# A change to a kernel

A Trainium2 kernel in Tile. Each change is traced through the code before it is run; then its result is given, and at the end why.

## The inputs

From the reference program:

~~~python
D_MODEL = 1024
BATCH = 1
SEQ = 512
DEPTH = 1
HEAD_DIM = 64
N_HEADS_MOBA = 8
N_HEADS_SB = 8
WIDTH_MOBA = N_HEADS_MOBA * HEAD_DIM
WIDTH_SB = N_HEADS_SB * HEAD_DIM
MOBA_BLOCK = 256
MOBA_TOPK = 3
MOBA_Q_CHUNK = 16
SB_Q_BLOCK = 128
REL_BUCKETS = 32
REL_MAX_DIST = 128
NORM_EPS = 1e-6
NEG_INF = -1e30
PROJ_SPLITS = [WIDTH_MOBA] * 4 + [WIDTH_SB] * 4 + [D_MODEL] * 2
IN_WIDTH = sum(PROJ_SPLITS)
SPLIT_POINTS = [int(c) for c in np.cumsum(PROJ_SPLITS)[:-1]]
kernel_name = "hybrid_moba_stickbreaking_block"
_drawn_inputs = setup_inputs
def setup_inputs(seed: int = 0) -> dict:
    key = jax.random.key(seed)
    ks = jax.random.split(key, 10)
    f32 = jnp.float32
    x = jax.random.normal(ks[0], (BATCH, SEQ, D_MODEL), f32)
    norm_w = 1.0 + 0.02 * jax.random.normal(ks[1], (DEPTH, D_MODEL), f32)
    w_in = jax.random.normal(ks[2], (DEPTH, D_MODEL, IN_WIDTH), f32) * D_MODEL ** -0.5
    merge_gate_b = 0.01 * jax.random.normal(ks[3], (DEPTH, 2 * D_MODEL), f32)
    q_norm_w = 1.0 + 0.02 * jax.random.normal(ks[4], (DEPTH, HEAD_DIM), f32)
    k_norm_w = 1.0 + 0.02 * jax.random.normal(ks[5], (DEPTH, HEAD_DIM), f32)
    rel_bias = 0.2 * jax.random.normal(ks[6], (N_HEADS_MOBA, REL_BUCKETS), f32)
    w_up_moba = jax.random.normal(ks[7], (DEPTH, WIDTH_MOBA, D_MODEL), f32) * WIDTH_MOBA ** -0.5
    w_up_sb = jax.random.normal(ks[8], (DEPTH, WIDTH_SB, D_MODEL), f32) * WIDTH_SB ** -0.5
    w_out = jax.random.normal(ks[9], (DEPTH, D_MODEL, D_MODEL), f32) * D_MODEL ** -0.5
    return {"x": x, "norm_w": norm_w, "w_in": w_in, "merge_gate_b": merge_gate_b,
            "q_norm_w": q_norm_w, "k_norm_w": k_norm_w, "rel_bias": rel_bias,
            "w_up_moba": w_up_moba, "w_up_sb": w_up_sb, "w_out": w_out}
def setup_inputs(seed=0):
    import zlib
    import numpy as np
    out = dict(_drawn_inputs(seed))
    spreads = {}
    factors = {'norm_w': 7.659,
     'merge_gate_b': 42.633,
     'q_norm_w': 8.0,
     'k_norm_w': 8.0,
     'rel_bias': 6.823}
    for name, (base, spread) in spreads.items():
        noise = np.random.default_rng([zlib.crc32(name.encode()), seed]).standard_normal(out[name].shape)
        drawn = base * np.exp(spread * noise) if base else spread * noise
        out[name] = __import__('jax').numpy.asarray(drawn.astype(out[name].dtype))
    for name, factor in factors.items():
        out[name] = (out[name] * factor).astype(out[name].dtype)
    return out
~~~

## The kernel

This version passes the check below. Parts that the changes do not touch are left out, as marked.

~~~python
from contextlib import ExitStack, nullcontext
import numpy as np
import concourse.bass as bass
import concourse.tile as tile
from concourse import mybir
from concourse._compat import with_exitstack
F32 = mybir.dt.float32
F32R = mybir.dt.float32r
BF16 = mybir.dt.bfloat16
AF = mybir.ActivationFunctionType
ALU = mybir.AluOpType
AX = mybir.AxisListType
P = 128
S = 512
HS = S // 2
D = 1024
KT = D // P
NT = S // P
H = 8
HD = 64
BUCKETS = 32
MAX_DIST = 128
EPS = 1e-6
BIG = 1e30
TW = S + P
SM = 32
WARM = 9
BLK = [0, 4, 7, 9, 10]
PQ = BLK[-1] * 32
TERMS = {"T1": ("11", "12"), "T2": ("22", "T1"), "T3": ("22", "12"), "T4": ("21", "T2")}
BLOCKS = [b + h for b in ("11", "21", "12", "22") for h in "ab"]
OUT = [b + h for b in ("11", "21", "T2", "T1", "T3", "22", "T4") for h in "ab"]
# ... lines 33 to 47 stand in the diff
    V, A, G, T = nc.vector, nc.scalar, nc.gpsimd, nc.tensor
    PSUM = bass.MemoryType.PSUM
    cp = ctx.enter_context(tc.tile_pool(name="cp", bufs=1))
    wp = ctx.enter_context(tc.tile_pool(name="wp", bufs=3))
    xp = ctx.enter_context(tc.tile_pool(name="xp", bufs=8))
    vp = ctx.enter_context(tc.tile_pool(name="vp", bufs=8))
    gp = ctx.enter_context(tc.tile_pool(name="gp", bufs=30))
    tp = ctx.enter_context(tc.tile_pool(name="tp", bufs=4))
    dp = ctx.enter_context(tc.tile_pool(name="dp", bufs=1, space=bass.MemoryType.DRAM))
    pp = ctx.enter_context(tc.tile_pool(name="pp", bufs=2, space=PSUM))
    BANKS = {"pj": 2, "s": 6}
    def bank(tag, name):
        return pp.tile([P, S], F32, tag=tag, bufs=BANKS[tag], name=name)
    def slot(name, dt=F32):
        return gp.tile([P, S], dt, tag="g", name=name)
    x0 = cp.tile([P, SM + S], F32, name="x0")
    raw0 = wp.tile([P, 1024], F32, tag="wr", bufs=3, name="wr0")
    nc.sync.dma_start(x0[:, :SM + P], xT[:, :SM + P])
    nc.scalar.dma_start(raw0[:, :S], w[0][:, :S])
    warm = tp.tile([P, P], BF16, tag="sx", bufs=2, name="warm")
    V.memset(warm, 0.0)
    half = cp.tile([P, NT], F32, name="half")
    G.memset(half, -0.5)
    spare = cp.tile([P, NT], F32, name="spare")
    A.activation(spare, half, AF.Copy)
    e_dr = dp.tile([H, TW], F32, name="e_dr")
    rb = cp.tile([H, BUCKETS], F32, name="rb")
    sm = x0[:, :SM]
    nw, mb, qw, kw = sm[:, 0:8], sm[:, 8:24], sm[:, 24:25], sm[:, 25:26]
# ... lines 77 to 102 stand in the diff
            for n in range(2):
                for name in names:
                    if n == 0:
                        sums[name] = vp.tile([P, H // 2, 2, P], F32, tag="v", name=name).rearrange("p a b d -> p (a b d)")
                    blk = TERMS[name[:2]][n]
                    src = sums[blk + name[2]] if blk[0] == "T" else w[WO + BLOCKS.index(blk + name[2])]
                    nc.gpsimd.dma_start(sums[name], src, **({"accum_op": ALU.add} if n else {}))
    count = [0]
    def load_w():
        while len(ahead) < 3 and count[0] < len(stream):
            ahead.append(fetch_w(count[0]))
            count[0] += 1
        return ahead.pop(0)
    def fetch_w(c):
        cuts = ((0, 512), (512, 1024)) if c < 2 else ((0, 1024),)
        item = stream[c]
# ... lines 119 to 125 stand in the diff
                    raw_x(2 * c)
                if a or c:
                    nc.sync.dma_start(raw[:, a:b], src[:, a:b])
                if a == 0 and c < 4:
                    for k in (0, 1) if c == 0 else (2 * c + 1,):
                        raw_x(k)
        hi = wp.tile([P, 1024], F32R, tag="wh", name=f"wh{c}")
        lo = wp.tile([P, 1024], F32R, tag="wl", name=f"wl{c}")
        if c == 0:
            low[c] = load_x(0)
        for a, b in cuts:
            A.activation(hi[:, a:b], raw[:, a:b], AF.Copy)
            with tc.issue_after(low[0]) if c == 0 else nullcontext():
                low[c] = V.tensor_tensor(lo[:, a:b], raw[:, a:b], hi[:, a:b].bitcast(F32), op=ALU.subtract).ins
        return hi, lo
    xH, xL = [], []
    xraw = {}
    def raw_x(k):
# ... lines 144 to 146 left out
        else:
            xraw[k] = slot(f"xr{k}")
# ... lines 149 to 151 left out
    def load_x(k):
        raw = xraw[k]
        h = xp.tile([P, S], F32R, tag="xh", name=f"xh{k}")
        l = xp.tile([P, S], F32R, tag="xl", name=f"xl{k}")
        if k == 0:
            for cs in (slice(0, P), slice(P, S)):
                V.tensor_scalar(h[:, cs], raw[:, cs], nw[:, k:k + 1], None, op0=ALU.mult)
        else:
            A.activation(h, raw, AF.Copy, scale=nw[:, k:k + 1])
        last = V.scalar_tensor_tensor(l, raw, nw[:, k:k + 1], h.bitcast(F32), op0=ALU.mult, op1=ALU.subtract)
# ... lines 162 to 168 left out
    GROUPS = (("s", "s", "s", "s"), ("s", "s", "pj", "pj"))
    end, guard = [None], [None]
    def mm3(ps, aH, aL, bH, bL, start, stop, on=False):
        with tc.issue_after(guard[0]) if guard[0] and start else nullcontext():
            T.matmul(ps, aH, bL, start=start, stop=False, skip_group_check=on)
        T.matmul(ps, aL, bH, start=False, stop=False, skip_group_check=on)
        end[0] = T.matmul(ps, aH, bH, start=False, stop=stop, skip_group_check=on).ins
    def section_tc(group, name, first=False, hooks=None):
        ps = [bank(GROUPS[group][t], f"{name}{t}") for t in range(NT)]
        for c in range(4):
            hi, lo = load_w()
            if first:
                for k in (2 * c, 2 * c + 1)[c == 0:]:
                    load_x(k)
            if first and c == 0:
                opening(ps, hi, lo)
            for kk, t in steps(c) if not first or c else ():
                k = 2 * c + kk
                cs = slice(kk * S, (kk + 1) * S)
                ts = slice(t * P, (t + 1) * P)
                mm3(ps[t], xH[k][:, ts], xL[k][:, ts], hi[:, cs], lo[:, cs], k == 0, k == KT - 1)
            if hooks and c in hooks:
                hooks[c]()
        return ps
    def section_k(hooks):
        psr = bank("pj", "psR")
        ps = [bank(GROUPS[1][t], f"ka{t}") for t in range(NT)]
        w_of = [load_w()]
        for c in range(4):
            tiles = ((0, range(3)), (1, range(3)), (0, (3,)), (1, (3,))) if c == 0 else ((c, range(NT)),) if c > 1 else ()
            for n, (cc, ts_of) in enumerate(tiles):
# ... lines 200 to 212 stand in the diff
        for k in range(2):
            for n, (x, y) in enumerate(((xH, hi), (xL, hi), (xH, lo))):
                for t in range(NT):
                    T.matmul(ps[t], x[k][:, t * P:(t + 1) * P], y[:, k * S:(k + 1) * S],
                             start=(k == 0 and n == 0), stop=False)
    def steps(c, n=NT):
        if c == 3:
            return [(kk, i) for i in range(n) for kk in range(2)]
        return [(kk, i) for kk in range(2) for i in range(n)]
    last = {}
    ss = cp.tile([P, 2, NT], F32, name="ss")
    r = cp.tile([P, NT], F32, name="r")
    ms = cp.tile([P, NT], F32, name="ms")
    ones = cp.tile([P, P], F32R, name="ones")
    spare_ones = cp.tile([P, P], F32, name="spare_ones")
    G.memset(spare_ones, 1.0)
    A.activation(ones, spare_ones, AF.Copy)
    def row_norm():
        for t in range(NT):
            for m in range(2):
                xn = slot(f"xn{t}{m}")
                nc.sync.dma_start(xn, x[t * P:(t + 1) * P, m * S:(m + 1) * S])
                A.activation(xn, xn, AF.Square, accum_out=ss[:, m, t:t + 1])
        with tc.issue_after(last["table"]):
            G.tensor_tensor(ms, ss[:, 0, :], ss[:, 1, :], op=ALU.add)
        G.tensor_scalar(ms, ms, 1.0 / D, EPS, op0=ALU.mult, op1=ALU.add)
        G.tensor_tensor(r, ms, half, op=ALU.pow)
    begin = cp.tile([P, S], F32, name="begin")
    G.memset(begin, 0.0)
    G.affine_select(out=begin, in_=begin, pattern=[[-1, S]], compare_op=ALU.not_equal, fill=1.0, base=S - P - 1,
                    channel_multiplier=1)
    oms = [cp.tile([P, n + 1], F32, name=f"om{n}{i}") for i, n in enumerate((P, 2 * P, S, S))]
    for om in oms:
        G.memset(om[:, om.shape[1] - 1:], 1.0)
    e_sb = cp.tile([H, TW], F32, name="e_sb")
    G.memset(e_sb, BIG)
    def bias_table():
        for b, m, n in _t5_runs():
            last["table"] = G.tensor_scalar(e_sb[:, m:m + n], rb[:, b:b + 1].to_broadcast([H, n]), -1.0, 1.0,
# ... lines 252 to 258 stand in the diff
    V.tensor_tensor(rr[1], r, rr[0].bitcast(F32), op=ALU.subtract)
    diag = [slot(f"diag{n}", F32R) for n in range(2)]
    eye = begin[:, S - P - 1:S - 1]
    V.tensor_tensor(diag[0].rearrange("p (t q) -> p t q", t=NT), eye.unsqueeze(1).to_broadcast([P, NT, P]),
                    rr[0].bitcast(F32).unsqueeze(2).to_broadcast([P, NT, P]), op=ALU.mult)
    for t in range(NT):
        A.activation(diag[1][:, t * P:(t + 1) * P], eye, AF.Copy, scale=rr[1][:, t:t + 1])
    def spread_rows(ps):
        T.matmul(ps, ones, diag[1], start=True, stop=False)
        T.matmul(ps, ones, diag[0], start=False, stop=True)
        A.activation(R, ps, AF.Copy)
    def normalize(k):
        raw = xraw[k]
        V.scalar_tensor_tensor(raw, raw, nw[:, k:k + 1], R, op0=ALU.mult, op1=ALU.mult)
        A.activation(xH[k], raw, AF.Copy)
        V.tensor_tensor(xL[k], raw, xH[k].bitcast(F32), op=ALU.subtract)
    mixed = {}
    def mix_x(k):
        a, b = xraw[k], xraw[k + 4]
        left, right = slice(0, HS), slice(HS, S)
        V.tensor_tensor(b[:, right], a[:, right], b[:, right], op=ALU.subtract)
        V.tensor_tensor(a[:, right], a[:, left], a[:, right], op=ALU.subtract)
        V.tensor_tensor(a[:, left], b[:, right], a[:, left], op=ALU.subtract)
        V.tensor_tensor(b[:, left], b[:, left], a[:, left], op=ALU.add)
        h = tp.tile([P, 4 * PQ], F32R, tag="pt", bufs=4, name=f"mx{k}")
        if k < 2:
            l = tp.tile([P, 4 * PQ], F32R, tag="turned", bufs=2, name=f"ml{k}")
            l = [l[:, n * S:(n + 1) * S] for n in range(2)]
        else:
            l = [tp.tile([P, S], F32R, tag=("p3", "sx")[n], bufs=2, name=f"ml{k}{n}") for n in range(2)]
        for n, raw in enumerate((a, b)):
            hi, lo = h[:, n * S:(n + 1) * S], l[n]
            A.activation(hi, raw, AF.Copy)
            V.tensor_tensor(lo, raw, hi.bitcast(F32), op=ALU.subtract)
            for cs, name in ((left, ("S2", "S4")[n]), (right, ("S3", "S1")[n])):
                mixed[name, k] = hi[:, cs], lo[:, cs]
# ... lines 295 to 298 left out
    def blocks(a):
        return a.rearrange("p (i t) -> p i t", t=P)
    def mirror(a):
        return blocks(a)[:, :, ::-1]
    def head_norm(ps, name, after=None, behind=None):
        st = tp.tile([P, NT, H], F32, tag="st", bufs=2, name=f"{name}st")
        for t in range(NT):
            sq = tp.tile([P, S], F32, tag="sx", bufs=2, name=f"{name}sq{t}")
            A.activation(sq, ps[t], AF.Square)
            V.reduce_sum(st[:, t, :], sq.rearrange("p (h d) -> p h d", h=H), axis=AX.X)
            with tc.issue_after(after) if after else nullcontext():
                G.tensor_scalar(st[:, t, :], st[:, t, :], ms[:, t:t + 1], None, op0=ALU.add)
            last[name] = after = G.tensor_tensor(st[:, t, :], st[:, t, :], half[:, :1].to_broadcast([P, H]),
                                                 op=ALU.pow).ins
            if behind and t in behind:
                after = behind[t](after)
        return st
    def head_rows(ps, name, st):
        rows = []
        for t in range(NT):
            n = slot(f"{name}n{t}")
            V.tensor_tensor(n.rearrange("p (h d) -> p h d", h=H), ps[t].rearrange("p (h d) -> p h d", h=H),
# ... lines 321 to 331 stand in the diff
            tr = vp.tile([P, H // 2, 2, P], F32, tag="v", name=f"{name}t{half}")
            tr = tr.rearrange("p a b d -> p (a b d)").rearrange("p (k i r) -> p k i r", k=8, i=NT)
            for i in range(NT):
                V.transpose(tr[:, :, i, :], rows[i][:, half * 256:(half + 1) * 256].rearrange("p (k c) -> p k c", k=8))
            for a in range(4):
                nc.sync.dma_start(bass.AP(tensor=dr.tensor, offset=dr.offset + half * 256 * S + a * P,
                                          ap=[[S, 32], [32 * S, 8], [1, P]]),
                                  tr[a * 32:(a + 1) * 32].rearrange("c k i r -> c k (i r)"))
        return dr
    def fetch(dr, name):
        res = []
        for p in range(H // 2):
            res.append(slot(f"{name}T{p}"))
            with tc.issue_after(summed[-1]):
                nc.gpsimd.dma_start(res[p], dr[p * P:(p + 1) * P, :])
# ... lines 347 to 369 stand in the diff
        with tc.issue_after(low[count[0] - 2]):
            rows = head_rows(ps, name, st[name])
        flipped[name] = flip(rows, name)
    flipped, raws = {}, {}
# ... lines 374 to 381 stand in the diff
                                                   spread(ps_qa, "qa"))})
    home = ["s"]
    def chunk_ct(name):
        hi, lo = load_w()
        ps = bank(home[0], name)
        for k in range(KT):
            ks = slice(k * P, (k + 1) * P)
            mm3(ps, hi[:, ks], lo[:, ks], xH[k], xL[k], k == 0, k == KT - 1)
        return ps
    def scores(br, p, q, k, res):
        (qh, ql), (kh, kl) = q[p], k[p]
        for grp in ((3,), (2,), (1, 0)):
            ps = [bank("s", f"s{br}{2 * p + b}{grp[0]}") for b in range(2)]
            c = 0
            for i in grp:
                n = (i + 1) * P
                for m, (x, y) in enumerate(((qh, kl), (ql, kh), (qh, kh))):
                    for b in range(2):
                        o = slice(b * HD, (b + 1) * HD)
                        T.matmul(ps[b][:, c:c + n], x[o, i * P:(i + 1) * P], y[o, :n], start=m == 0, stop=m == 2)
                for b in range(2):
                    res[2 * p + b][i] = ps[b][:, c:c + n]
                c += n
    def softmax(h, sc, rows, bias, tiles):
        for i in tiles:
            n = (i + 1) * P
            p = tp.tile([P, n], F32, tag=f"p{i}", bufs=2, name=f"pa{h}{i}")
            m = tp.tile([P, 3], F32, tag="m", bufs=8, name=f"m{h}{i}")
            V.tensor_tensor_reduce(p, sc[i], bias[:, S - n:], scale=1.0, scalar=3e38, op0=ALU.add,
# ... lines 411 to 417 stand in the diff
        for i in tiles:
            n = (i + 1) * P
            z = sc[i]
            om = oms[i]
            e = om.shape[1]
            with tc.issue_after(evicted[-1]):
                A.activation(om[:, e - 1 - n:e - 1], z, AF.Sigmoid, scale=-1.0)
            p = tp.tile([P, n], F32, tag=f"p{i}", bufs=2, name=f"pb{h}{i}")
            A.activation(p, z, AF.Sigmoid)
            sx = tp.tile([P, S], F32, tag="sx", bufs=2, name=f"sx{h}{i}")
            V.tensor_tensor_scan(sx[:, n - 1::-1] if n == S else sx[:, :n][:, ::-1], om[:, e - n:][:, ::-1],
                                 begin[:, S - n:][:, ::-1], 0.0, op0=ALU.mult, op1=ALU.add)
            V.tensor_tensor(p, p, sx[:, :n], op=ALU.mult)
            rows[i] = p
    def turn(br, h, rows):
        turned = tp.tile([P, 4, BLK[-1], 32], F32, tag="turned", bufs=2, name=f"turned{br}{h}")
        for i in (3, 2, 1, 0):
            for j in range(0, i + 1, 2):
                n = min(2, i + 1 - j)
                step = (BLK[j + 1] - 1 - BLK[j]) if n == 2 else 1
                at = BLK[j] + i - j
                V.transpose(turned[:, :, at:at + (n - 1) * step + 1:step, :].rearrange("p q j r -> p j q r"),
                            rows[i][:, j * P:(j + n) * P].rearrange("p (j q c) -> p j q c", j=n, q=4))
        return turned
    def put(br, h, turned):
        dr = dp.tile([P, 4 * PQ], F32, tag="pd", bufs=4, name=f"pd{br}{h}")
# ... lines 444 to 448 left out
    def get(br, h, dr):
        pt = tp.tile([P, 4 * PQ], F32, tag="pt", bufs=4, name=f"pt{br}{h}")
        nc.scalar.dma_start(pt, dr)
        return pt
    ocol = {}
    def weighted(tag, br, p, vv, pts):
        po = bank(tag, f"po{br}{p}")
        for j in reversed(range(NT)):
            for b in range(2):
                o, c = slice(b * HD, (b + 1) * HD), (2 * p + b) * HD
                src = pts[b].rearrange("p (a n) -> p a n", a=4)[:, :, BLK[j] * 32:BLK[j + 1] * 32]
                with tc.issue_after(end[0]):
                    guard[0] = T.matmul(po[o, :].rearrange("p (a n) -> p a n", a=4)[:, :, j * 32:],
                                        vv[j][:, c:c + HD], src, start=j == NT - 1, stop=j == 0,
                                        skip_group_check=True).ins
        ocol[br, p] = u = slot(f"o{br}{p}")
# ... lines 465 to 480 stand in the diff
        g = slot(f"gl{i}")
        evicted.append(A.activation(g, ps, AF.Sigmoid, bias=mb[:, i:i + 1]).ins)
        gates[i] = g
    for i, word in enumerate(FRONT):
        f_g(int(word.split(":")[1]))
        if i == 0:
            norm(ps_ka, "ka", after=summed[0])
# ... lines 488 to 494 stand in the diff
        elif i == 3:
            spread(ps_ka, "ka")
            mix_x(3)
# ... lines 498 to 504 stand in the diff
            for kk, t in ([(kk, t) for kk in range(2) for t in range(2)] if c == 0 else
                          [(kk, t) for t in range(2) for kk in range(2)]):
# ... lines 507 to 521 stand in the diff
            A.activation(v_of["a"][t], X[t], AF.Copy)
        product(Y, s4, True)
        top = [slot(f"vb{t}") for t in range(2)]
        for t in range(2):
            A.activation(top[t], Y[t], AF.Copy)
# ... lines 527 to 538 stand in the diff
        Y = [bank("s", f"vw{t}") for t in range(2)]
        product(Y, s1, True)
        for t in range(2):
# ... lines 542 to 552 stand in the diff
        oH[br, p] = slot(f"oh{br}{p}", F32R)
        oL[br, p] = slot(f"ol{br}{p}", F32R)
        A.activation(oH[br, p], u, AF.Copy)
# ... lines 556 to 579 stand in the diff
        yL.append(xp.tile([P, S], F32R, tag="xl", name=f"yl{n}"))
        part(yH[n], yL[n], g, slice(0, HS))
    def part(hi, lo, raw, cs, at=None):
        at = at or cs
        A.activation(hi[:, at], raw[:, cs], AF.Copy)
        V.tensor_tensor(lo[:, at], raw[:, cs], hi[:, at].bitcast(F32), op=ALU.subtract)
    def sums_21(k):
        d, a, b = gates[k], gates[8 + k], gates[12 + k]
        V.tensor_tensor(d[:, :HS], a[:, :HS], a[:, HS:], op=ALU.subtract)
        V.tensor_tensor(a[:, HS:], a[:, HS:], b[:, HS:], op=ALU.subtract)
        V.tensor_tensor(a[:, :HS], a[:, HS:], a[:, :HS], op=ALU.subtract)
        sH.append(slot(f"sh{k}", F32R))
        sL.append(slot(f"sl{k}", F32R))
        part(sH[k], sL[k], a, slice(0, S))
    def sum_4(k):
        a, b = gates[8 + k], gates[12 + k]
        V.tensor_tensor(b[:, :HS], b[:, :HS], a[:, :HS], op=ALU.add)
        part(yH[k], yL[k], b, slice(0, HS), slice(HS, S))
    def split_3(k):
# ... lines 599 to 611 stand in the diff
        return PAIRS[m][0], 2 * PAIRS[m][1] + b
    def finish(m, tag="s"):
        br, p = PAIRS[m]
# ... lines 615 to 621 stand in the diff
        if m > 1:
            finish(m - 2, "pj")
        for b in range(2):
            h = 2 * p + b
# ... lines 626 to 646 stand in the diff
    A22 = [(yH[k + 4][:, right], yL[k + 4][:, right]) for k in range(4)]
    S4 = [(yH[k][:, right], yL[k][:, right]) for k in range(4)]
    def rows_of(r, c, t):
        return slice((2 * r + t) * P, (2 * r + t + 1) * P), slice(c * S, (c + 1) * S)
    def residual(r, c):
        res = []
        for t in range(2):
            res.append(slot(f"xres{r}{c}{t}"))
            nc.sync.dma_start(res[t], x[rows_of(r, c, t)])
        return res
    def store(res, r, c, late=True):
        for t in range(2):
            ts, ms = rows_of(r, c, t)
            if late:
                nc.gpsimd.dma_start(res[t], x[ts, ms], accum_op=ALU.add)
            nc.sync.dma_start(out[ts, ms], res[t])
    def take(ps, name):
        res = [slot(f"{name}{t}") for t in range(2)]
        for t in range(2):
            A.activation(res[t], ps[t], AF.Copy)
        return res
    def add(res, a, b, op=ALU.add):
        for t in range(2):
            V.tensor_tensor(res[t], a[t], b[t], op=op)
    X, Z = ([bank("s", f"{n}{t}") for t in range(2)] for n in ("ox", "oz"))
    product(X, A11, True)
    for k in range(4):
        sums_21(k)
        if k == 1:
            r11 = take(X, "r11")
# ... lines 677 to 686 left out
    Y = [bank("s", f"oy{t}") for t in range(2)]
# ... lines 688 to 701 left out
    last = bank("pj", "last")
    parts = ((0, X[0], 0, S), (1, X[1], 0, HS), (1, last, HS, S))
    for c in range(2):
        hi, lo = load_w()
        for t, ps, a, b in parts:
            for kk in range(2):
                k = 2 * c + kk
                ts, cs = slice(t * P, (t + 1) * P), slice(kk * S + a, kk * S + b)
                mm3(ps[:, :b - a], A22[k][0][:, ts], A22[k][1][:, ts], hi[:, cs], lo[:, cs], ps is last and k == 0,
                    k == 3, True)
            if c:
                V.tensor_tensor(r21[t][:, a:b], ps[:, :b - a], r21[t][:, a:b], op=ALU.add)
# ... lines 714 to 722 left out
    return [(int(bucket[a]), a, b - a) for a, b in zip(edges, edges[1:])]
def _layout(x, norm_w, w_in, merge_gate_b, q_norm_w, k_norm_w, rel_bias, w_up_moba, w_up_sb, w_out):
    x2 = np.ascontiguousarray(x[0])
    xT = x2.T.reshape(KT, P, S).transpose(1, 0, 2).reshape(P, KT * S)
    win = w_in[0]
    parts = []
    def rows(a):
        parts.append(a.reshape(-1, 2, P, S).transpose(0, 2, 1, 3).reshape(-1, P, 1024))
    def cols(a):
        parts.append(a.reshape(KT, P, -1, P).transpose(2, 1, 0, 3).reshape(-1, P, 1024))
    def cut(c, n=S):
# ... lines 734 to 744 stand in the diff
            cols(cut(first[kind] + int(i) * P, P))
    parts.append(ub)
    for m in range(2):
        rows(w_out[0][:, m * S:(m + 1) * S])
    w = np.ascontiguousarray(np.concatenate(parts, axis=0))
    small = np.zeros((P, SM), np.float32)
    small[:, 0:8] = norm_w[0].reshape(KT, P).T
    small[:, 8:24] = merge_gate_b[0].reshape(16, P).T
    small[:, 24] = np.tile(q_norm_w[0], 2)
    small[:, 25] = np.tile(k_norm_w[0], 2)
    xT = np.ascontiguousarray(np.concatenate([small, xT], axis=1))
    return {"x": x2, "xT": xT, "w": w, "rel": np.ascontiguousarray(rel_bias)}
def kernel(**inputs):
# ... lines 758 to 763 left out
    for name, a in arrays.items():
        feeds[f"in_{name}"] = a
        args.append(nc.dram_tensor(f"in_{name}", a.shape, mybir.dt.from_np(a.dtype), kind="ExternalInput").ap())
    args.append(nc.dram_tensor("out_y", (S, D), F32, kind="ExternalOutput").ap())
# ... lines 768 to 771 left out
~~~

## The check

Each version is built for the chip and then run in the instruction-level simulator with its race detector on. The run must end, and the outputs must be finite and agree with the reference within bounds. A version can fail by a data race, a semaphore race, a deadlock, NaN or inf, wrong values, a read of memory that it has not written, or a refusal by the build. The simulator fills memory that was never written with NaN and refuses most reads of bytes that still belong to an earlier tile. Tile gives a tile its slot at its first write; tiles of one tag take their slots in the order in which the code first writes them, while other ready work may be reordered; a deadlock over slots is found when the kernel is built.

## Change 1, to the kernel above

~~~diff
--- before.py
+++ after.py
@@ -33,15 +33,16 @@
 SUMS = {(4, 1): ("T1a",), (5, 1): ("T1b",), (6, 1): ("T2a",)}
 Y_SUMS = {0: ("T2b",), 2: ("T3a", "T3b"), 5: ("T4a", "T4b")}
 FRONT = ("g:0", "g:1", "g:2", "g:3", "g:4", "g:5", "g:6")
-FILLS = ("q:0", "k:0", "za:0", "",
-         "za:1", "q:1", "g:7", "",
-         "k:1", "za:2", "g:8", "",
-         "q:2", "za:3", "g:9", "",
-         "k:2", "q:3", "zb:0", "g:10",
-         "zb:1", "k:3", "up:0", "g:11",
-         "zb:2", "g:12", "up:1", "g:13",
-         "zb:3", "g:14", "up:2", "up:3",
-         "g:15")
+MIDDLE = ("g:7",)
+FILLS = (("za:0", "za:1"),
+         ("za:2", "g:8"),
+         ("za:3", "g:9"),
+         ("zb:0", "g:10"),
+         ("zb:1", "g:11", "g:12"),
+         ("zb:2", "up:0", "g:13"),
+         ("zb:3", "up:1", "g:14"),
+         ("g:15", "up:2"),
+         ("up:3",))
 @with_exitstack
 def hybrid_layer(ctx: ExitStack, tc: tile.TileContext, x, xT, w, rel, out):
     nc = tc.nc
@@ -77,26 +78,29 @@
     ahead, low, sums = [], {}, {}
     turn_of = cp.tile([1, 1], F32, name="turn_of")
     WO = w.shape[0] - len(BLOCKS)
-    WV, VOUT = 8, [("v", b + h) for b in ("11", "22", "T2", "21", "T3", "T1", "T4") for h in "ab"]
-    stream = list(range(WV)) + list(range(16, 16 + len(FRONT))) + VOUT + list(range(16 + len(FRONT), WO)) + OUT
+    BASE = {"v": 8, "q": 16}
+    ORDER = {"v": ("11", "22", "T2", "21", "T3", "T1", "T4"), "q": ("11", "22", "T2", "T1", "21", "T3", "T4")}
+    VOUT, QOUT = ([(kind, b + h) for b in ORDER[kind] for h in "ab"] for kind in "vq")
+    WF = 24 + len(FRONT)
+    stream = list(range(8)) + list(range(24, WF)) + VOUT + QOUT[:-2] + [WF] + QOUT[-2:] + list(range(WF + 1, WO)) + OUT
     def block(name, base):
         return w[base + BLOCKS.index(name)]
-    def load_v(name, part, after):
-        t = vp.tile([P, H // 2, 2, P], F32, tag="v", name=f"v{name}{part}").rearrange("p a b d -> p (a b d)")
-        sums["v", name + part] = t
+    def load_sum(kind, name, part, after):
+        t = vp.tile([P, H // 2, 2, P], F32, tag="v", name=f"{kind}{name}{part}").rearrange("p a b d -> p (a b d)")
+        sums[kind, name + part] = t
         with tc.issue_after(after):
-            return nc.gpsimd.dma_start(t, block(TERMS[name][0] + part, WV)).ins
-    def add_v(name, part, after):
+            return nc.gpsimd.dma_start(t, block(TERMS[name][0] + part, BASE[kind])).ins
+    def add_sum(kind, name, part, after):
         if name == "T4":
-            sums["v", "T4" + part] = sums["v", "T2" + part]
+            sums[kind, "T4" + part] = sums[kind, "T2" + part]
         two = TERMS[name][1] if name != "T4" else "21"
-        src = sums["v", two + part] if two[0] == "T" else block(two + part, WV)
+        src = sums[kind, two + part] if two[0] == "T" else block(two + part, BASE[kind])
         with tc.issue_after(after):
-            return nc.gpsimd.dma_start(sums["v", name + part], src, accum_op=ALU.add).ins
-    def each(step, names, after):
+            return nc.gpsimd.dma_start(sums[kind, name + part], src, accum_op=ALU.add).ins
+    def each(step, kind, names, after):
         for name in names:
             for half in "ab":
-                after = step(name, half, after)
+                after = step(kind, name, half, after)
         return after
     def sum_w(names, done):
         with tc.issue_after(G.tensor_copy(turn_of, done[:1, :1].bitcast(F32)).ins):
@@ -119,7 +123,7 @@
         if item in sums:
             raw = sums[item]
         else:
-            src = w[item] if isinstance(item, int) else block(item[1], WV) if item[0] == "v" else block(item, WO)
+            src = w[item] if isinstance(item, int) else block(item[1], BASE[item[0]]) if isinstance(item, tuple) else block(item, WO)
             raw = wp.tile([P, 1024], F32, tag="wr", bufs=3, name=f"wr{c}") if c else raw0
             for a, b in cuts:
                 if a == 0 and 0 < c < 4:
@@ -200,13 +204,13 @@
                 if cc == len(w_of):
                     w_of.append(load_w())
                 hi, lo = w_of[cc]
-                for kk, t in ([(kk, t) for t in ts_of for kk in range(2)] if cc == 3 else
-                              [(kk, t) for kk in range(2) for t in ts_of]):
+                for at, (kk, t) in enumerate([(kk, t) for t in ts_of for kk in range(2)] if cc == 3 else
+                                             [(kk, t) for kk in range(2) for t in ts_of]):
                     k = 2 * cc + kk
                     cs, ts = slice(kk * S, (kk + 1) * S), slice(t * P, (t + 1) * P)
                     mm3(ps[t], xH[k][:, ts], xL[k][:, ts], hi[:, cs], lo[:, cs], k == 0, k == KT - 1)
-                if c == 0 and n == 0:
-                    spread_rows(psr)
+                    if c == 0 and n == 1 and at == 0:
+                        spread_rows(psr)
             hooks[c]()
         return ps
     def opening(ps, hi, lo):
@@ -252,7 +256,7 @@
                                             op0=ALU.mult, op1=ALU.mult).ins
         nc.gpsimd.dma_start(e_dr, e_sb)
     ps_qa = section_tc(0, "qa", first=True, hooks={0: bias_table, 3: row_norm})
-    loaded = each(load_v, ("T1", "T2"), G.tensor_scalar(ms, ms, HD * EPS, None, op0=ALU.mult).ins)
+    loaded = each(load_sum, "v", ("T1", "T2"), G.tensor_scalar(ms, ms, HD * EPS, None, op0=ALU.mult).ins)
     R = cp.tile([P, S], F32, name="R")
     rr = [cp.tile([P, NT], dt, name=f"rr{n}") for n, dt in enumerate((F32R, F32))]
     A.activation(rr[0], r, AF.Copy)
@@ -321,11 +325,6 @@
                             st[:, t, :].unsqueeze(2).to_broadcast([P, H, HD]), op=ALU.mult)
             rows.append(n)
         return rows
-    def split(ps, name, scale):
-        hi, lo = slot(f"{name}h", F32R), slot(f"{name}l", F32R)
-        A.activation(hi, ps, AF.Copy, scale=scale)
-        V.scalar_tensor_tensor(lo, ps, scale, hi.bitcast(F32), op0=ALU.mult, op1=ALU.subtract)
-        return hi, lo
     def flip(rows, name):
         dr = dp.tile([S, S], F32, name=f"{name}dr")
         for half in range(2):
@@ -347,23 +346,21 @@
         return res
     def by_block(a):
         return a.rearrange("p i (a r) -> p i a r", a=4)
-    def split_flipped(raws, name):
-        res = []
-        for p, raw in enumerate(raws):
-            hi, lo = slot(f"{name}{p}h", F32R), slot(f"{name}{p}l", F32R)
-            src = raw.rearrange("p (a i r) -> p i a r", a=4, i=NT)
-            h, l = (by_block(blocks(x)) for x in (hi, lo))
-            if name == "qa":
-                whole = slot(f"{name}{p}")
-                A.activation(by_block(mirror(whole)), src, AF.Copy, scale=nqk)
-                src, h, l = whole, hi, lo
-            A.activation(h, src, AF.Copy)
-            V.tensor_tensor(l, src, h.bitcast(F32), op=ALU.subtract)
-            res.append((hi, lo))
-        return res
+    def split_flipped(name, p):
+        raw = raws[name][p]
+        hi, lo = slot(f"{name}{p}h", F32R), slot(f"{name}{p}l", F32R)
+        src = raw.rearrange("p (a i r) -> p i a r", a=4, i=NT)
+        h, l = (by_block(blocks(x)) for x in (hi, lo))
+        if name == "qa":
+            whole = slot(f"{name}{p}")
+            A.activation(by_block(mirror(whole)), src, AF.Copy, scale=nqk)
+            src, h, l = whole, hi, lo
+        A.activation(h, src, AF.Copy)
+        V.tensor_tensor(l, src, h.bitcast(F32), op=ALU.subtract)
+        parts[name, p] = hi, lo
     nqk = cp.tile([P, 1], F32, name="nqk")
     G.tensor_scalar(nqk, qw, -HD ** 0.5, kw, op0=ALU.mult, op1=ALU.mult)
-    st, qa, ka, summed = {}, [], [], []
+    st, parts, summed = {}, {}, []
     def norm(ps, name, **order):
         st[name] = head_norm(ps, name, **order)
     def spread(ps, name):
@@ -374,8 +371,8 @@
     def bring(name):
         raws[name] = fetch(flipped[name], name)
     ps_ka = section_k({0: lambda: norm(ps_qa, "qa", after=loaded, behind={
-                                           1: lambda after: each(add_v, ("T1",), after),
-                                           3: lambda after: summed.append(each(load_v, ("T3",), each(add_v, ("T2",), after)))}),
+                                           1: lambda after: each(add_sum, "v", ("T1",), after),
+                                           3: lambda after: summed.append(each(load_sum, "v", ("T3",), each(add_sum, "v", ("T2",), after)))}),
                                        1: lambda: (normalize(0), normalize(1)),
                                        2: lambda: (normalize(2), normalize(3)),
                                        3: lambda: (normalize(4), normalize(5), normalize(6), normalize(7),
@@ -411,7 +408,10 @@
                                    op1=ALU.min, accum_out=m[:, 0:1])
             A.activation(p, p, AF.Exp, bias=m[:, 0:1], scale=-1.0, accum_out=m[:, 1:2])
             V.reciprocal(m[:, 2:3], m[:, 1:2])
-            V.tensor_scalar(p, p, m[:, 2:3], None, op0=ALU.mult)
+            if i > 1:
+                A.activation(p, p, AF.Copy, scale=m[:, 2:3])
+            else:
+                V.tensor_scalar(p, p, m[:, 2:3], None, op0=ALU.mult)
             rows[i] = p
     evicted = []
     def stick(h, sc, rows, bias, tiles):
@@ -465,16 +465,12 @@
         dst, z = (by_block((mirror if br == "a" else blocks)(x)) for x in (u, zr[br, p]))
         V.tensor_tensor(dst, po.rearrange("p (a i r) -> p a i r", a=4, i=4).rearrange("p a i r -> p i a r"), z,
                         op=ALU.mult)
-    zr, qb, kb = {}, [], []
+    zr = {}
     def f_z(br, p):
         ps = chunk_ct(f"z{br}{p}")
         zr[br, p] = slot(f"z{br}{p}")
         A.activation(zr[br, p], ps, AF.Sigmoid)
         V.tensor_tensor(zr[br, p], ps, zr[br, p], op=ALU.mult)
-    def f_q(p):
-        qb.append(split(chunk_ct(f"qb{p}"), f"qb{p}", HD ** -0.5))
-    def f_k(p):
-        kb.append(split(chunk_ct(f"kb{p}"), f"kb{p}", 1.0))
     gates = {}
     def f_g(i):
         ps = chunk_ct(f"gl{i}")
@@ -488,7 +484,7 @@
             mix_x(0)
         elif i == 1:
             mix_x(1)
-            summed.append(each(add_v, ("T3",), last["ka"]))
+            summed.append(each(add_sum, "v", ("T3",), last["ka"]))
         elif i == 2:
             bring("qa")
             mix_x(2)
@@ -498,7 +494,8 @@
         elif i == 4:
             bring("ka")
         elif i == 5:
-            qa.extend(split_flipped(raws["qa"], "qa"))
+            split_flipped("qa", 0)
+            split_flipped("qa", 1)
     def product(ps, a, start):
         for c in range(2):
             hi, lo = load_w()
@@ -507,15 +504,15 @@
                 k = 2 * c + kk
                 ts, cs = slice(t * P, (t + 1) * P), slice(kk * S, (kk + 1) * S)
                 mm3(ps[t], a[k][0][:, ts], a[k][1][:, ts], hi[:, cs], lo[:, cs], start and k == 0, k == 3, True)
+    a11, a12 = ([(xH[k + d][:, :HS], xL[k + d][:, :HS]) for k in range(4)] for d in (0, 4))
+    a22 = [(xH[k + 4][:, HS:], xL[k + 4][:, HS:]) for k in range(4)]
+    s1, s2, s3, s4 = ([mixed[f"S{n}", k] for k in range(4)] for n in (1, 2, 3, 4))
     def values():
         v_of = {}
         for br in "ab":
             two = [vp.tile([P, H // 2, 2, P], F32, tag="v", name=f"v{br}s{t}").rearrange("p a b d -> p (a b d)")
                    for t in range(2)]
             v_of[br] = [two[t // 2][:, t % 2 * S:(t % 2 + 1) * S] for t in range(NT)]
-        a11, a12 = ([(xH[k + d][:, :HS], xL[k + d][:, :HS]) for k in range(4)] for d in (0, 4))
-        a22 = [(xH[k + 4][:, HS:], xL[k + 4][:, HS:]) for k in range(4)]
-        s1, s2, s3, s4 = ([mixed[f"S{n}", k] for k in range(4)] for n in (1, 2, 3, 4))
         X, Z, Y = ([bank("s", f"v{n}{t}") for t in range(2)] for n in "xzy")
         product(X, a11, True)
         for t in range(2):
@@ -527,12 +524,14 @@
         product(X, s2, False)
         for t in range(2):
             V.tensor_tensor(top[t], top[t], X[t], op=ALU.subtract)
-        each(add_v, ("T4",), last["ka"])
+        summed.append(each(add_sum, "v", ("T4",), last["ka"]))
         product(Z, a12, True)
         for t in range(2):
             V.tensor_tensor(v_of["a"][t], Z[t], v_of["a"][t], op=ALU.add)
-        ka.extend(split_flipped(raws["ka"], "ka"))
+        split_flipped("ka", 0)
+        split_flipped("ka", 1)
         product(X, s3, False)
+        summed.append(each(add_sum, "q", ("T1",), each(load_sum, "q", ("T1",), summed[-1])))
         low_b = [slot(f"vc{t}") for t in range(2)]
         for t in range(2):
             A.activation(low_b[t], X[t], AF.Copy)
@@ -542,11 +541,48 @@
             V.tensor_tensor(v_of["b"][2 + t], Y[t], low_b[t], op=ALU.subtract)
         for t in range(2):
             V.tensor_tensor(v_of["b"][t], Y[t], top[t], op=ALU.add)
+        summed.append(each(add_sum, "q", ("T2",), each(load_sum, "q", ("T2",), summed[-1])))
         product(X, a22, False)
         for t in range(2):
             A.activation(v_of["a"][2 + t], X[t], AF.Copy)
         return v_of
     v_of = values()
+    def rows_b():
+        X, Y, Z = ([bank("s", f"q{n}{t}") for t in range(2)] for n in "xyz")
+        q, k = ([slot(f"{n}r{t}") for t in range(NT)] for n in "qk")
+        product(X, a11, True)
+        for t in range(2):
+            A.activation(q[t], X[t], AF.Copy, scale=HD ** -0.5)
+        product(Y, s4, True)
+        for t in range(2):
+            A.activation(k[t], Y[t], AF.Copy)
+        product(X, s2, False)
+        for t in range(2):
+            V.tensor_tensor(k[t], k[t], X[t], op=ALU.subtract)
+        Y = [bank("s", f"qw{t}") for t in range(2)]
+        product(Y, s1, True)
+        summed.append(each(load_sum, "q", ("T3",), summed[-1]))
+        for t in range(2):
+            A.activation(k[2 + t], Y[t], AF.Copy)
+        for t in range(2):
+            V.tensor_tensor(k[t], Y[t], k[t], op=ALU.add)
+        summed.append(each(add_sum, "q", ("T4",), each(add_sum, "q", ("T3",), summed[-1])))
+        product(Z, a12, True)
+        for t in range(2):
+            V.scalar_tensor_tensor(q[t], Z[t], HD ** -0.5, q[t], op0=ALU.mult, op1=ALU.add)
+        product(X, s3, False)
+        for t in range(2):
+            V.tensor_tensor(k[2 + t], k[2 + t], X[t], op=ALU.subtract)
+        home[0] = "pj"
+        f_g(7)
+        flipped["kb"] = flip(k, "kb")
+        product(X, a22, False)
+        for t in range(2):
+            A.activation(q[2 + t], X[t], AF.Copy, scale=HD ** -0.5)
+        bring("kb")
+        flipped["qb"] = flip(q, "qb")
+        bring("qb")
+    rows_b()
     oH, oL = {}, {}
     def split_o(br, p):
         u = ocol[br, p]
@@ -556,24 +592,36 @@
         V.tensor_tensor(oL[br, p], u, oH[br, p].bitcast(F32), op=ALU.subtract)
     yH, yL = [], []
     sH, sL, s3 = [], [], []
-    def up(br, c):
+    def up(br, c, done=None):
         hi, lo = load_w()
         us = [bank(home[0] if br == "a" or 2 * c + u > 5 else "s", f"y{br}{2 * c + u}") for u in range(2)]
-        order = [(u, p) for u in range(2) for p in range(4)]
-        if br == "b" and c == 0:
-            order.sort(key=lambda at: (max(at[1], 1), at))
-        for u, p in order:
+        def inner(u, p):
             ks = slice((u * 4 + p) * P, (u * 4 + p + 1) * P)
             mm3(us[u], hi[:, ks], lo[:, ks], oH[br, p], oL[br, p], p == 0, p == 3)
-        for u, ps in enumerate(us):
+        def close(u):
             n = 2 * c + u
             g = gates[n if br == "a" else 8 + n]
-            V.tensor_tensor(g, ps, g, op=ALU.mult)
+            V.tensor_tensor(g, us[u], g, op=ALU.mult)
             if br == "b":
                 V.tensor_tensor(g, g, gates[n], op=ALU.add)
                 split_y(n)
                 if n in Y_SUMS:
                     sum_w(Y_SUMS[n], yH[n])
+        if done is None:
+            for u in range(2):
+                for p in range(4):
+                    inner(u, p)
+                close(u)
+            return
+        for ps in ((0, 1), (2,)):
+            for u in range(2):
+                for p in ps:
+                    inner(u, p)
+        def rest():
+            for u in range(2):
+                inner(u, 3)
+                close(u)
+        done.append(rest)
     def split_y(n):
         g = gates[8 + n]
         yH.append(xp.tile([P, S], F32R, tag="xh", name=f"yh{n}"))
@@ -599,13 +647,13 @@
         t = slot(f"s3{k}", F32R)
         s3.append((t[:, :HS], t[:, HS:]))
         part(*s3[k], gates[k], slice(0, HS))
-    make = {"za": lambda i: f_z("a", i), "zb": lambda i: f_z("b", i), "q": f_q, "k": f_k, "g": f_g,
-            "up": lambda i: up("a", i)}
-    fills = [[(kind, int(i)) for kind, i in (word.split(":") for word in part.split())] for part in FILLS]
-    def fill(tag="pj"):
-        home[0] = tag
-        for kind, i in fills.pop(0):
-            make[kind](i)
+    make = {"za": lambda i: f_z("a", i), "zb": lambda i: f_z("b", i), "g": f_g, "up": lambda i: up("a", i)}
+    fills = [list(part) for part in FILLS]
+    def fill(m):
+        if fills[m]:
+            kind, i = fills[m].pop(0).split(":")
+            home[0] = "s" if kind == "up" else "pj"
+            make[kind](int(i))
     PAIRS = [("a", p) for p in range(H // 2)] + [("b", p) for p in range(H // 2)]
     done = {}
     def head(m, b):
@@ -615,7 +663,7 @@
         weighted(tag, br, p, v_of[br], [done.pop((m, b)) for b in range(2)])
         split_o(br, p)
     for m, (br, p) in enumerate(PAIRS):
-        q, k = (qa, ka) if br == "a" else (qb, kb)
+        q, k = ([parts[f"{n}{br}", i] if (f"{n}{br}", i) in parts else None for i in range(H // 2)] for n in "qk")
         sc, rw = {h: [None] * NT for h in (2 * p, 2 * p + 1)}, {h: [None] * NT for h in (2 * p, 2 * p + 1)}
         with tc.issue_after(end[0]):
             scores(br, p, q, k, sc)
@@ -626,21 +674,31 @@
             bias = load_bias(h) if br == "a" else None
             (softmax if br == "a" else stick)(h, sc[h], rw[h], bias, (3, 2, 1, 0))
             done[m, b] = put(br, h, turn(br, h, rw[h]))
-            fill()
+            fill(m)
             if not b:
                 done[m, 0] = get(*head(m, 0), done[m, 0])
-        for b in range(2):
-            if not b:
-                done[m, 1] = get(*head(m, 1), done[m, 1])
-            if (m, b) in SUMS:
-                sum_w(SUMS[m, b], done[m, b])
-            fill("pj" if (b or not fills[1]) and m < 7 else "s")
-    fill()
-    for m in (6, 7):
-        finish(m)
-    assert not fills
-    for c in range(4):
-        up("b", c)
+        done[m, 1] = get(*head(m, 1), done[m, 1])
+        if (m, 1) in SUMS:
+            sum_w(SUMS[m, 1], done[m, 1])
+        if m < 2:
+            for n in "qk":
+                split_flipped(n + "a", 2 + m)
+        elif 2 < m < 7:
+            for n in "qk":
+                split_flipped(n + "b", m - 3)
+        fill(m)
+    fill(8)
+    assert not any(fills)
+    finish(6, "pj")
+    begun = []
+    for c in range(2):
+        up("b", c, begun)
+    finish(7, "pj")
+    up("b", 2, begun)
+    for rest in begun:
+        rest()
+    home[0] = "pj"
+    up("b", 3)
     left, right = slice(0, HS), slice(HS, S)
     A11 = [(yH[k][:, left], yL[k][:, left]) for k in range(4)]
     A12 = [(yH[k + 4][:, left], yL[k + 4][:, left]) for k in range(4)]
@@ -734,11 +792,11 @@
         return win[:, c:c + n]
     def ups(a):
         return a.reshape(4, P, 4, 2, P).transpose(2, 1, 3, 0, 4).reshape(4, P, 1024)
-    for c in (0, 512, 1024, 3072):
+    for c in (0, 512, 1024, 3072, 2048, 2560):
         rows(cut(c))
     ua, ub = ups(w_up_moba[0]), ups(w_up_sb[0])
-    first = {"za": 1536, "g": 4096, "q": 2048, "k": 2560, "zb": 3584}
-    for kind, i in (word.split(":") for word in " ".join(FRONT + FILLS).split()):
+    first = {"za": 1536, "g": 4096, "zb": 3584}
+    for kind, i in (word.split(":") for part in (FRONT, MIDDLE) + FILLS for word in part):
         if kind == "up":
             parts.append(ua[int(i):int(i) + 1])
         else:
~~~

### Trace

1. Hunks in order.
 - `FILLS`: regrouped per pair, with q and k fills gone and `MIDDLE` holding `g:7`.
 - Stream: `BASE`, `ORDER`, `QOUT`, `WF`; `load_sum`/`add_sum` take a kind, touching pool `vp` tag "v" (8 slots).
 - `fetch_w`: source by kind.
 - `section_k`: `spread_rows` moves into n == 1.
 - `split_flipped`: handles one pair per call and stores into `parts`; tag "g", 30 slots.
 - `softmax`: the scaling for i > 1 moves to ScalarE.
 - `f_q`, `f_k` and `split` are removed.
 - `values`: adds q sums; a11..s4 are hoisted.
 - `rows_b`: new, with PSUM "s", "g" slots, and flips through DRAM.
 - `up`: can be split in two, using `begun`.
 - Main loop: three `fill(m)` calls per pair and late splits.
 - `_layout`: weight order.

2. Does the weight order agree? `rows` for columns 2048 and 2560 puts q in chunks 16..19 and k in 20..23, so `BASE["q"]` = 16 gives 11 and 21 as q, 12 and 22 as k. FRONT begins at 24 and `WF` = 31 is `g:7`. `rows_b` consumes 11, 22, T2, T1, 21, T3, then `f_g(7)`, then T4, which is `QOUT[:-2] + [WF] + QOUT[-2:]`. Each product loads two items. The order closes.

3. Is any sum fetched before it exists? `load_w` keeps three ahead, so item i+2 is fetched at the load of i. T2a is fetched at the load of 22a; T2 was loaded and added before `product(X, a22, False)` in `values`. T3a is fetched at the load of 21a, after the T3 add. T4a is fetched at the load of T3b, after the T4 add into T2's buffer, whose reads were emitted earlier. Closed by the emission order.

4. Is the algebra the one of `values`? k[t] = Y − X after s2, then + s1 product; k[2+t] = Y − X after s3; q[t] = scaled X + scaled Z; q[2+t] = scaled X after a22. Each matches its counterpart in `values`. The name `s3` is later rebound by `sH, sL, s3 = [], [], []`, but `rows_b()` has run by then. `parts` is rebound only at the end.

5. "v" slots: after `values`, four hold v_of, two T1, two T2. T3 takes T1's two, whose readers ran at the loads of T2a and T2b. The kb flip takes T3's, the qb flip the next two freed. No shortage.

6. Weight slots "wh" and "wl" (3 each): in the tail, `up("b", 1)` fetches chunk 3 while chunk 0 still waits for `rest`. Its split waits for a slot, but `rest` of chunk 0 needs only `finish(7)`, which other ready work reaches, and chunks 1 and 2 already hold their slots. PSUM "s" holds exactly 2+2+2 = 6. In `section_k` the fetch of chunk 3 likewise waits behind ka3, which waits for psR, whose reader is ready work. No cycle appears here under reordering.

7. Does the "g" tag with `bufs=30` still suffice? The passing code made qb and kb parts only as fills; now `bring("kb")` and `bring("qb")` take 4 + 4 raws before the loop. After `rows_b`: gates 0..6 and 7 = 8, qaT2, qaT3, kaT2, kaT3 = 4, qa and ka parts for pairs 0 and 1 = 8, kbT = 4, qbT = 4. Total 28.

8. First trip, m = 0. `za:0`, `za:1` give 30. `scores` ends the use of four parts: 26. Splitting qa2 takes whole, hi, lo (29) and frees raw and whole (27); ka2 goes to 29, then 28. m = 1: −4, +za2, +g8, then +4 −2 = 28. m = 2: −4 = 24, `finish(0)` nets +1 (oh and ol in, za0 out), za3 and g9 in: 27. m = 3: −4 = 23, finish(1) 24, zb0 25, g10 26, split b0 ends at 28. All fit.

9. m = 4. After scores and `finish(2)`: 25; zb1 26, g11 27. Split qb1: hi, lo 29, raw out 28. Split kb1: hi, lo 30, raw out 29. It just fits. Then the third fill g12: 30. By name: gates 0..12 = 13, oh/ol of a0..a2 = 6, za3, zb0, zb1 = 3, b1 parts = 4, qbT2, qbT3, kbT2, kbT3 = 4; 30 as well.

10. m = 5. `scores` of pair b1 frees four: 26. `finish(3)`: u in, za3 out, oh and ol in, u out: 27. `zb:2`: 28. `up:0` writes gates in place, no slot. By name: 13 gates, 8 oh/ol, zb0..zb2 = 3, four raws: 28. Now `split_flipped(n + "b", m - 3)` with index 2. For qb2: hi and lo make 30, qbT2 leaves: 29. For kb2: `A.activation(h, src, AF.Copy)` takes slot 30. `V.tensor_tensor(l, src, h.bitcast(F32), op=ALU.subtract)` needs a 31st, while kbT2 is still its own source.

11. Can some other tile leave first?
 - qb2 hi/lo and kb2 hi are read by `scores` of m = 6, which needs kb2 lo.
 - qbT3 and kbT3 leave only through splits whose tiles come later in the tag.
 - zb0 leaves in `finish(4)`, whose `u = slot(...)` is later in the tag.
 - oh/ol of branch a are read last by `up:3`, whose weight chunk stands behind g13, zb3, g14 and g15. With three "wh" slots and two "pj" banks those need their own new "g" slots to drain.
 - gates 0..12 last until the `up("b", ...)` and later sums.
 
 Tiles of one tag are first written in code order, so nothing can pass kb2 lo. This is a cycle on every schedule.

12. Do unseen lines rescue this? The body of `load_bias` and some loop lines are left out; any "g" use there could only add. The slot calls for gates, z, oh, ol and raws are all printed.

13. Remaining: `A.activation(p, p, AF.Copy, scale=m[:, 2:3])` is an SBUF operand with a per-partition scale, which the Trainium skill's ScalarE page allows. `scalar_tensor_tensor` on `Z[t]` has one PSUM tensor input, within the limit of the PSUM page.

14. Weighing: data order, algebra, "v", "wh" and PSUM close. The "g" tag needs 31 of 30 slots at kb2 lo in pair 5, with no release independent of it. The forecast is a slot deadlock found by the build.

Verdict before the run: it deadlocks (chance of passing: 10 in 100).

### Result

The version deadlocked.

~~~text
DeadlockException: Deadlock detected!
Tile kb2l_2797 (needed by I-2799, InstTensorTensor from kernel.py::359) is waiting for a slot of tag 'g' of pool 'gp' (bufs=30); all of that tag's slots are held by gl0_634, gl10_2354, gl11_2550, gl12_2597, gl1_698, gl2_743, gl3_795, gl4_866, gl5_907, gl6_952, gl7_1513, gl8_1964, gl9_2164, kb2h_2796, kbT2_1576, kbT3_1578, oha0_2019, oha1_2209, oha2_2407, oha3_2640, ola0_2020, ola1_2210, ola2_2408, ola3_2641, qb2h_2792, qb2l_2793, qbT3_1605, zb0_2281, zb1_2478, zb2_2711.
Tile zb3_2920 (needed by I-2921, InstMatmult from kernel.py::177) is waiting for a slot of tag 'pj' of pool 'pp' (bufs=2); all of that tag's slots are held by gl13_2806, pob0_2863.
Tile wh61_2988 (needed by I-2990, InstActivation from kernel.py::141) is waiting for a slot of tag 'wh' of pool 'wp' (bufs=3); all of that tag's slots are held by wh58_2754, wh59_2802, wh60_2916.
Tile wr64_3219 (needed by I-3220, InstDMACopy from kernel.py::132) is waiting for a slot of tag 'wr' of pool 'wp' (bufs=3); all of that tag's slots are held by wr61_2986, wr62_3034, wr63_3148.
If the tiles on a line above must be live at the same time, raise bufs= for their tag or give some of them another tag.
  line 826, in kernel: with tile.TileContext(nc) as tc:
~~~

## Trying a fix

Step 10 of the trace found this fault: `kb2l` is its 31st tile, and the 30 holders printed for tag 'g' are its 28 plus `qb2h`, `qb2l`, `kb2h`, less `qbT2`. The repair defers `zb:2`, first read by `finish(6)`, and draws the `up` fills forward.

~~~diff
--- before.py
+++ after.py
@@ -40,8 +40,8 @@
          ("zb:0", "g:10"),
          ("zb:1", "g:11", "g:12"),
-         ("zb:2", "up:0", "g:13"),
-         ("zb:3", "up:1", "g:14"),
-         ("g:15", "up:2"),
-         ("up:3",))
+         ("up:0", "up:1", "zb:2"),
+         ("up:2", "up:3", "zb:3"),
+         ("g:13", "g:14"),
+         ("g:15",))
 @with_exitstack
 def hybrid_layer(ctx: ExitStack, tc: tile.TileContext, x, xT, w, rel, out):
~~~

Before the m = 5 splits 27 tiles are live; `kb2l` makes 30, `kbT2` leaves, and `zb:2` makes 30. At m = 6 the count is again 27 before splitting, and `up:3` releases eight. `_layout` follows `FILLS`, so weights stay in order. New risk: `up:0` and `up:2` run after one head, when that head has released three of six "s" banks; two suffice. The unbuilt tail could still hide another fault. Chance of passing: 77 in 100.

The patched version passed the check.

The pass confirms that deferring `zb:2` past the splits in the trip m = 5 leaves `kb2l` a slot, and that no later shortage stops the build; the patched version was not run on a chip. The forecast's 27 at m = 6 holds after `finish(4)`; after `up:3` it is 19. The patch cures the fault for the check and gives up the change's fill order from m = 5 on. Fetching the b raws per pair would be another place, which was not tried.

## Why change 1 failed

The check's text decides it: a tile takes its slot at its first write, and tiles of one tag are first written in code order, so a release that needs the waiting tile or a later tile of its tag cannot help it. Before the change `split` took the b heads' q and k straight from PSUM, so no b raws stood in tag "g" beside the gates.

On a chip. The build stops while the instructions are being ordered, so no program exists and nothing reaches a chip.

The trace in hindsight. Steps 7 to 11 decided it. Step 8 counts `za:0` and `za:1` before `scores`, which the code puts first: in code order the count goes to 24 and then to 26, not to 30 and then to 26. The other running counts recount correctly. Step 12 rested on left-out lines, chiefly the body of `load_bias`; the message's holder list contains no tile from them, which settles that doubt for the moment of the stop. The first run could not test the data order, the algebra or the tail of steps 2 to 6. The patched version keeps those lines apart from the order of the fills, and its pass bears out steps 2 to 4; it also shows that the check finds no second fault in the lines that the patch keeps. It does not show that the change's own later fills would have fitted.

To carry over. When a change adds tiles to a tag or keeps them live longer, count that tag by name at each allocation of every trip, including the split that needs its new halves while its source is still held.
